# A change to a kernel

A Trainium2 kernel in raw Bass. Each change is traced through the code before it is run; then its result is given, and at the end why.

## The inputs

From the reference program:

~~~python
D_MODEL = 1024
BATCH = 1
SEQ = 256
DEPTH = 2
HEAD_DIM = 64
ATT_HEADS = (D_MODEL // 2) // HEAD_DIM
ATT_WIDTH = ATT_HEADS * HEAD_DIM
DILATED_BRANCHES = ((128, 1), (512, 4), (2048, 16))
ATT_BLOCK = 128
CONV_WIDTH = D_MODEL // 4
CONV_K = 3
GLA_HEADS = 4
GLA_VAL_WIDTH = D_MODEL // 4
GLA_KEY_WIDTH = GLA_VAL_WIDTH // 2
GLA_DV = GLA_VAL_WIDTH // GLA_HEADS
GLA_DK = GLA_KEY_WIDTH // GLA_HEADS
GLA_GATE_RANK = 16
GLA_GATE_TAU = 16.0
GLA_CHUNK = 32
MIX_WIDTH = ATT_WIDTH + CONV_WIDTH + GLA_VAL_WIDTH
IN_WIDTHS = (ATT_WIDTH, ATT_WIDTH, ATT_WIDTH,
             CONV_WIDTH, CONV_WIDTH, CONV_WIDTH,
             GLA_KEY_WIDTH, GLA_KEY_WIDTH,
             GLA_VAL_WIDTH, GLA_VAL_WIDTH,
             GLA_GATE_RANK)
IN_TOTAL = sum(IN_WIDTHS)
D_FF_DENSE = 2816
N_EXPERTS = 8
TOP_K = 2
D_FF_EXPERT = 3584
ROPE_THETA = 10000.0
EPS = 1e-6
NEG = -1e30
kernel_name = "hybrid_dilated_conv_gla_moe_trunk"
_drawn_inputs = setup_inputs
def setup_inputs(seed: int = 0) -> dict:
    key = jax.random.key(seed)
    ks = jax.random.split(key, 20)
    n_dense = (DEPTH + 1) // 2
    n_moe = DEPTH // 2
    nrm = jax.random.normal
    f32 = jnp.float32
    return {
        "x": nrm(ks[0], (BATCH, SEQ, D_MODEL), f32),
        "mix_norm": 1.0 + 0.02 * nrm(ks[1], (DEPTH, D_MODEL), f32),
        "w_in": nrm(ks[2], (DEPTH, D_MODEL, IN_TOTAL), f32) * D_MODEL ** -0.5,
        "w_gate_lr": nrm(ks[3], (DEPTH, GLA_GATE_RANK, GLA_KEY_WIDTH), f32) * GLA_GATE_RANK ** -0.5,
        "b_gate_lr": 0.1 * nrm(ks[4], (DEPTH, GLA_KEY_WIDTH), f32),
        "conv_w": nrm(ks[5], (DEPTH, CONV_K, CONV_WIDTH), f32) * CONV_K ** -0.5,
        "gla_norm": 1.0 + 0.02 * nrm(ks[6], (DEPTH, GLA_VAL_WIDTH), f32),
        "w_out": nrm(ks[7], (DEPTH, MIX_WIDTH, D_MODEL), f32) * MIX_WIDTH ** -0.5,
        "ffn_norm": 1.0 + 0.02 * nrm(ks[8], (DEPTH, D_MODEL), f32),
        "dense_w_gate": nrm(ks[9], (n_dense, D_MODEL, D_FF_DENSE), f32) * D_MODEL ** -0.5,
        "dense_w_up": nrm(ks[10], (n_dense, D_MODEL, D_FF_DENSE), f32) * D_MODEL ** -0.5,
        "dense_w_down": nrm(ks[11], (n_dense, D_FF_DENSE, D_MODEL), f32) * D_FF_DENSE ** -0.5,
        "router": nrm(ks[12], (n_moe, D_MODEL, N_EXPERTS), f32) * D_MODEL ** -0.5,
        "exp_w_gate": nrm(ks[13], (n_moe, N_EXPERTS, D_MODEL, D_FF_EXPERT), f32) * D_MODEL ** -0.5,
        "exp_w_up": nrm(ks[14], (n_moe, N_EXPERTS, D_MODEL, D_FF_EXPERT), f32) * D_MODEL ** -0.5,
        "exp_w_down": nrm(ks[15], (n_moe, N_EXPERTS, D_FF_EXPERT, D_MODEL), f32) * D_FF_EXPERT ** -0.5,
        "final_norm": 1.0 + 0.02 * nrm(ks[16], (D_MODEL,), f32),
    }
def setup_inputs(seed=0):
    import zlib
    import numpy as np
    out = dict(_drawn_inputs(seed))
    spreads = {}
    factors = {'gla_norm': 3.219, 'final_norm': 2.866}
    for name, (base, spread) in spreads.items():
        noise = np.random.default_rng([zlib.crc32(name.encode()), seed]).standard_normal(out[name].shape)
        drawn = base * np.exp(spread * noise) if base else spread * noise
        out[name] = __import__('jax').numpy.asarray(drawn.astype(out[name].dtype))
    for name, factor in factors.items():
        out[name] = (out[name] * factor).astype(out[name].dtype)
    return out
~~~

## The kernel

This version passes the check below. Parts that the changes do not touch are left out, as marked.

~~~python
from contextlib import ExitStack
import numpy as np
import concourse.bass as bass
from concourse import mybir
F32 = mybir.dt.float32
F32R = mybir.dt.float32r
I32 = mybir.dt.int32
U32 = mybir.dt.uint32
U8 = mybir.dt.uint8
ALU = mybir.AluOpType
ACT = mybir.ActivationFunctionType
AX_X = mybir.AxisListType.X
P = 128
D = 1024
SEQ = 256
# ... lines 16 to 30 left out
N_EXP = 8
F_EXP = 3584
FB = 256
UNIT = 2048
RAW = 6
SPLIT = 3
MIX_UNITS = 16
DENSE_BLOCKS = F_DENSE // FB
EXP_BLOCKS = F_EXP // FB
DENSE_UNITS = 3 * DENSE_BLOCKS
EXP_UNITS = 3 * EXP_BLOCKS
PAIRS = EXP_BLOCKS // 2
BASE_MIX = (0, MIX_UNITS + DENSE_UNITS)
BASE_DENSE = MIX_UNITS
BASE_MOE = 2 * MIX_UNITS + DENSE_UNITS
# ... lines 46 to 56 left out
C_ID, C_TRI, C_ONES, C_STRI, C_IOTA = 0, 128, 256, 384, 512
# ... lines 58 to 89 left out
    for n, half in enumerate(LEVELS[1:]):
# ... lines 91 to 95 left out
def build(nc, x, stream, w_z, w_gate, conv_w, gla_gain, gains, router, gain_t, consts, masks, out):
    with ExitStack() as ctx:
        def sb(name, shape, dt=F32):
            return ctx.enter_context(nc.sbuf_tensor(name, shape, dt))
        def sem(name):
            return ctx.enter_context(nc.semaphore(name))
        ps = ctx.enter_context(nc.psum_tensor("ps", [P, 8, 512], F32))
# ... lines 103 to 121 left out
        gate_x = sb("gate_x", [P, 2, FB])
        act_x = sb("act_x", [P, 2, FB])
        aT_hi = sb("aT_hi", [P, 2, 2, P], F32R)
        aT_lo = sb("aT_lo", [P, 2, 2, P], F32R)
# ... lines 126 to 155 left out
        ident = cst[:, C_ID:C_ID + P]
# ... lines 157 to 196 left out
        g_qk = act_x[:, :, :]
        bcum = work[:, 768:1024]
        c_gate = gate_x[:, :, :]
# ... lines 200 to 220 left out
        in_x0, in_x1, in_gain0, in_ident, in_cst, in_mask, in_small, in_gain, in_wz = (
            sem(n) for n in ("in_x0", "in_x1", "in_gain0", "in_ident", "in_cst", "in_mask", "in_small", "in_gain", "in_wz"))
        first_in, first_hi, first_lo = sem("first_in"), sem("first_hi"), sem("first_lo")
        gain_ps = sem("gain_ps")
        landed = [sem(f"landed{i}") for i in range(RAW)]
        hi_done, lo_done, unit_used = sem("hi_done"), sem("lo_done"), sem("unit_used")
        dve_chain, act_chain, pool_chain = sem("dve_chain"), sem("act_chain"), sem("pool_chain")
        sq_act, hn_done, hnT_ps, hnT_hi, hnT_lo = (sem(n) for n in ("sq_act", "hn_done", "hnT_ps", "hnT_hi", "hnT_lo"))
        gain_used, first_tile, res_done = sem("gain_used"), sem("first_tile"), sem("res_done")
        wz_h, wz_l, zT_ps, zT_cp, zl_ps = (sem(n) for n in ("wz_h", "wz_l", "zT_ps", "zT_cp", "zl_ps"))
        zlog_done, loga_done, b_ps, b_cp = (sem(n) for n in ("zlog_done", "loga_done", "b_ps", "b_cp"))
        rope_mul, rope_add, qT_ps, kT_ps, qT_cp, kT_cp = (sem(n) for n in ("rope_mul", "rope_add", "qT_ps", "kT_ps", "qT_cp", "kT_cp"))
        v_cp, f_cp, t_cp = sem("v_cp"), sem("f_cp"), sem("t_cp")
        s_ps, s_max, s_exp, pT_ps, pT_cp, att_ps, att_norm, att_T, att_hi, att_lo = (
            sem(n) for n in ("s_ps", "s_max", "s_exp", "pT_ps", "pT_cp", "att_ps", "att_norm", "att_T", "att_hi", "att_lo"))
        conv_u, conv_g, conv_out, conv_hi, conv_lo = (sem(n) for n in ("conv_u", "conv_g", "conv_out", "conv_hi", "conv_lo"))
        dec_sub, dec_exp, qe_done, ke_done, lv_ps, lv_cp, o_ps, o_sq, o_done, oT_ps, oT_hi, oT_lo = (
            sem(n) for n in ("dec_sub", "dec_exp", "qe_done", "ke_done", "lv_ps", "lv_cp", "o_ps", "o_sq", "o_done",
                             "oT_ps", "oT_hi", "oT_lo"))
        class FfnSems:
            def __init__(self, name):
                self.gu_first = sem(f"{name}_gu_first")
                self.silu = sem(f"{name}_silu")
                self.mul = sem(f"{name}_mul")
                self.aT_ps = sem(f"{name}_aT_ps")
# ... lines 246 to 251 stand in the diff
        half_aT_ps, half_aT_hi, half_aT_lo = sem("half_aT_ps"), sem("half_aT_hi"), sem("half_aT_lo")
        half_tile, row_gain, row_root, row_ready = sem("half_tile"), sem("row_gain"), sem("row_root"), sem("row_ready")
        disp_done, ga_ps, ga_act, ga_dve, gaT_ps, ga_hi, ga_lo, slot_ps, slot_cp, y_hi, y_lo = (
            sem(n) for n in ("disp_done", "ga_ps", "ga_act", "ga_dve", "gaT_ps", "ga_hi", "ga_lo", "slot_ps", "slot_cp", "y_hi", "y_lo"))
        sc_ps, sc_add = sem("sc_ps"), sem("sc_add")
        tok_out, none_set, none_out, id_ps, id_cp, ga_in, y_done, y_out, row_done, fin_in = (
            sem(n) for n in ("tok_out", "none_set", "none_out", "id_ps", "id_cp", "ga_in", "y_done", "y_out", "row_done", "fin_in"))
        end_half, end_hi, end_lo, end_ps, over_done = (sem(n) for n in ("end_half", "end_hi", "end_lo", "end_ps", "over_done"))
        fin_dve, fin_act, hg_dve, hg_pool, root_done, out_sem = (
            sem(n) for n in ("fin_dve", "fin_act", "hg_dve", "hg_pool", "root_done", "out_sem"))
        end_w_hi, end_w_lo = sem("end_w_hi"), sem("end_w_lo")
        def load_unit(sp, n, d=0, row=None):
# ... lines 264 to 266 left out
            src = stream[row] if isinstance(row, int) else stream[bass.ds(row, 1)].rearrange("a p c -> (a p) c")
            sp.dma_start(raw[:, n % RAW, :], src).then_inc(landed[n % RAW], 16)
# ... lines 269 to 279 left out
        def lo_unit(dve, n, d=0):
            dve.wait_ge(hi_done, d * RAW + (n + 1))
            nc.vector.tensor_tensor(home(n, 1), raw[:, n % RAW, :], home(n, 0).bitcast(F32),
                                    ALU.subtract).then_inc(lo_done, 1)
        PASSES = ((0, 0), (1, 0), (0, 1))
        ALL_EXP = N_EXP * EXP_UNITS // RAW
        def w(n, part, a, b):
            return home(n, part)[:, a:b]
        def used(eng, n, d=0):
            eng.wait_ge(unit_used, d * RAW + n)
        block = ctx.enter_context(nc.Block())
        @block.sync
        def _(sp):
# ... lines 293 to 306 left out
            for n in range(BASE_MIX[1] - DENSE_UNITS % RAW, BASE_MOE):
                load_unit(sp, n)
            firsts, pair = (0, 1, 3, 4), (6, 7, 9, 10, 2, 5)
            for j, at in enumerate(firsts):
                load_unit(sp, BASE_MOE + j, row=BASE_MOE + at)
            with sp.Fori(0, N_EXP * PAIRS - 1) as i:
                for j, at in enumerate(pair):
                    load_unit(sp, BASE_MOE + 4 + j, i, row=i * RAW + (BASE_MOE + at))
# ... lines 315 to 330 left out
            with sp.If(n_over > 0):
                with sp.Fori(0, n_over) as k:
                    e = sp.value_load(over_i[0:1, bass.ds(k + 1, 1)], min_val=0, max_val=N_EXP - 1)
                    d = k * EXP_LAPS + ALL_EXP
                    for j, at in enumerate(firsts):
                        load_unit(sp, BASE_MOE + j, d, row=e * EXP_UNITS + (BASE_MOE + at))
                    with sp.Fori(0, PAIRS - 1) as i:
                        for j, at in enumerate(pair):
                            load_unit(sp, BASE_MOE + 4 + j, d + i, row=e * EXP_UNITS + i * RAW + (BASE_MOE + at))
                    for j, at in enumerate((-4, -1)):
                        load_unit(sp, BASE_MOE + EXP_UNITS - 2 + j, d, row=e * EXP_UNITS + (BASE_MOE + EXP_UNITS + at))
# ... lines 342 to 347 left out
        def _(pool):
# ... lines 349 to 421 left out
            pool.wait_ge(y_out, 16 * (N_EXP - 1))
# ... lines 423 to 432 left out
        def _(act):
# ... lines 434 to 438 left out
            def copy(dst, src, scale=1.0):
                return nc.scalar.activation(dst, src, ACT.Copy, scale=scale)
# ... lines 441 to 454 left out
            def norm_first():
# ... lines 456 to 460 left out
                copy(w_hi[:, 0, 0:UNIT // 2], raw[:, 0, 0:UNIT // 2]).then_inc(first_hi, 1)
                act.wait_ge(landed[0], 16)
                copy(w_hi[:, 0, UNIT // 2:UNIT], raw[:, 0, UNIT // 2:UNIT]).then_inc(hi_done, 1)
# ... lines 464 to 468 left out
            def mixer(L):
# ... lines 470 to 474 left out
                copy(wz_hi[:, :, :], wz[:, :, :]).then_inc(wz_h, 1)
# ... lines 476 to 483 left out
                copy(zT[0:2 * RANK, :], ps[0:2 * RANK, 7, 0:SEQ]).then_inc(zT_cp, 1)
# ... lines 485 to 491 left out
                if L == 0:
                    act.wait_ge(rt_g, 1)
                    copy(rt_hi[:, :, :], rt[:, :, :]).then_inc(rt_h, 1)
                act.wait_ge(qT_ps, L + 1)
                copy(qT[:, :, :], ps[:, 4:6, :].rearrange("p b (a t) -> p (b a) t", a=2), -HD ** -0.5).then_inc(qT_cp, 1)
                split(6)
                split(7)
                used(act, n0 + 6)
                copy(v_sb[:, :, :], ps[:, 0:2, :]).then_inc(v_cp, 1)
# ... lines 501 to 508 left out
                def probsT_copy(hd):
# ... lines 510 to 512 left out
                    copy(probsT[:, hd % 2, :], ps[:, 6, 0:3 * P]).then_inc(pT_cp, 1)
                def att_copy(g):
                    act.wait_ge(att_T, 2 * L + g + 1)
                    copy(mixT_hi[:, 2 * g:2 * g + 2, :], ps[:, 4 + g, :].rearrange("p (a t) -> p a t", a=2)).then_inc(att_hi, 1)
# ... lines 517 to 532 left out
                used(act, n0 + 8)
                copy(g_qk[:, 0, :], ps[:, 2, 0:SEQ], GK ** -0.5).then_inc(f_cp, 1)
                copy(g_qk[:, 1, :], ps[:, 2, SEQ:2 * SEQ]).then_inc(f_cp, 1)
                probsT_copy(5)
                probs_exp(7)
                copy(cc[:, :, :], ps[:, 3, :].rearrange("p (f t) -> p f t", f=2)).then_inc(f_cp, 1)
# ... lines 539 to 544 left out
                used(act, n0 + 10)
                copy(c_gate, ps[:, 1, :].rearrange("p (f t) -> p f t", f=2)).then_inc(conv_g, 1)
                split(12)
                split(13)
                used(act, n0 + 12)
                copy(gvo[:, :, :], ps[:, 2:4, :]).then_inc(t_cp, 1)
                split(14)
                act.wait_ge(conv_out, L + 1)
                copy(mixT_hi[:, 4:6, :], cy[:, :, :]).then_inc(conv_hi, 1)
                act.wait_ge(t_cp, 2 * L + 1)
                nc.scalar.activation(gvo[:, :, SEQ:2 * SEQ], gvo[:, :, SEQ:2 * SEQ], ACT.Silu).then_inc(t_cp, 1)
# ... lines 556 to 559 left out
                for f in range(2):
                    copy(mixT_hi[:, 6 + f, :], ps[:, 5 + f, 0:SEQ], gg[:, L, f:f + 1]).then_inc(oT_hi, 1)
            def ffn_block(S, tiles, B, par, n, d=0):
                for t in range(tiles):
                    s = t if tiles == 2 else par
                    if t < tiles - 1:
                        act.wait_ge(S.gu_first, B + 1)
                    else:
                        used(act, n, d)
                    nc.scalar.activation(gate_x[:, s, :], ps[:, 4 + s, 0:FB], ACT.Silu,
                                         scale=rs[:, t:t + 1] if tiles == 2 else 1.0).then_inc(S.silu, 1)
            def last_block(n):
                for t in range(TT):
                    if t == 0:
                        act.wait_ge(fd.gu_first, DENSE_BLOCKS)
                    else:
                        used(act, n)
                    nc.scalar.activation(gate_x[:, t, :], ps[:, 4 + t, 0:FB], ACT.Silu, scale=rs[:, t:t + 1]).then_inc(fd.silu, 1)
                    if t == 1:
                        hi_unit(act, END_UNIT + 2)
                    act.wait_ge(half_aT_ps, t + 1)
# ... lines 581 to 590 stand in the diff
            def gather_hi(e, q, bank=2):
                for g in range(2):
                    act.wait_ge(gaT_ps, e * 2 + (g + 1))
                    copy(xT_hi[:, 4 * g:4 * g + 4, q * P:(q + 1) * P],
                         ps[:, bank + g, :].rearrange("p (k s) -> p k s", k=4)).then_inc(ga_hi, 1)
            def y_copy(e, n, d):
                used(act, n, d)
                if e:
                    act.wait_ge(y_out, 16 * e)
                copy(y_sb, ps[:, 0:2, :].rearrange("p a d -> p (a d)")).then_inc(y_done, 1)
            def expert_out(k, n, d):
                used(act, n, d)
                act.wait_ge(slot_cp, 3 * (k + 2))
# ... lines 604 to 636 stand in the diff
            normed_hi(1, 0)
            squares(1, 0)
            hi_unit(act, n0 + 1)
            hi_unit(act, n0 + 2)
# ... lines 641 to 643 left out
            ffn_block(fd, 2, 0, 0, n0 + 2)
            hi_unit(act, n0 + 3)
            with act.Fori(0, (DENSE_BLOCKS - 1) // 2 - 1) as i:
                for p in range(2):
                    B = i * 2 + p
                    m = n0 + 4 + 3 * p
                    hi_unit(act, m, i)
                    ffn_aT(fd, 2, B, p)
                    hi_unit(act, m + 1, i)
                    ffn_block(fd, 2, B + 1, 0, m, i)
# ... lines 654 to 656 left out
            ffn_aT(fd, 2, DENSE_BLOCKS - 3, 0)
            hi_unit(act, m + 1)
            ffn_block(fd, 2, DENSE_BLOCKS - 2, 0, m)
# ... lines 660 to 662 left out
            ffn_aT(fd, 2, DENSE_BLOCKS - 2, 1)
# ... lines 664 to 666 left out
            def row_scale(t):
                act.wait_ge(row_gain, t + 1)
                act.wait_ge(row_root, t + 1)
                copy(hn[:, t, :], hn[:, t, :], rs[:, t:t + 1]).then_inc(row_ready, 1)
            squares(3, 0)
            normed_hi(3, 0)
            hi_unit(act, BASE_MOE)
# ... lines 674 to 678 left out
            hi_unit(act, BASE_MOE + 1)
            row_scale(1)
            hi_unit(act, BASE_MOE + 2)
# ... lines 682 to 687 left out
            for e in range(1, N_EXP - 1):
                expert(e, e % 2, e * EXP_LAPS, True, True)
            last = N_EXP - 1
# ... lines 691 to 695 left out
            copy(ys_hi[:, 0:512], ps[:, 0, :], w_slot[:, 0:1]).then_inc(end_hi, 1)
            used(act, ALL_UNITS)
            copy(ys_hi[:, 512:D], ps[:, 1, :], w_slot[:, 0:1]).then_inc(y_hi, 1)
# ... lines 699 to 702 left out
            copy(spare[:, 0, 0:512], hg[0], rs[:, 0:1]).then_inc(fin_act, 1)
            act.wait_ge(hg_dve, 1)
            copy(spare[:, 1, 512:D], hg[1], rs[:, 1:2]).then_inc(fin_act, 1)
            with act.If(n_over > 0):
                copy(tok_hi[:, :, :], hn[:, :, :]).then_inc(tok_h, 1)
                with act.Fori(0, n_over) as k:
                    e = k + N_EXP
                    d = k * EXP_LAPS + ALL_EXP
                    hi_unit(act, BASE_MOE, d)
                    hi_unit(act, BASE_MOE + 1, d)
                    gathered(k)
                    gather_hi(e, 0)
                    hi_unit(act, BASE_MOE + 2, d)
                    first_pair(e, d)
                    expert(e, 0, d, False, False)
                    expert_out(k, BASE_MOE + EXP_UNITS, d)
# ... lines 719 to 722 left out
        def _(dve):
# ... lines 724 to 728 left out
            def rsqrt_mean(src, n, width, y):
# ... lines 730 to 786 left out
            def normed_lo(i, t, halves=(0, 1)):
                for half in halves:
                    dve.wait_ge(hnT_hi, 4 * i + 2 * t + half + 1)
                    hi = xT_hi[:, 4 * half:4 * half + 4, t * P:(t + 1) * P].bitcast(F32)
                    nc.vector.tensor_tensor(xT_lo[:, 4 * half:4 * half + 4, t * P:(t + 1) * P],
                                            ps[:, 2 * t + half, :].rearrange("p (k q) -> p k q", k=4), hi,
                                            ALU.subtract).then_inc(hnT_lo, 1)
# ... lines 794 to 807 left out
            def norm_first():
# ... lines 809 to 811 left out
                nc.vector.tensor_tensor(w_lo[:, 0, 0:UNIT // 2], raw[:, 0, 0:UNIT // 2], w_hi[:, 0, 0:UNIT // 2].bitcast(F32),
                                        ALU.subtract).then_inc(first_lo, 1)
                normed_lo(0, 0, (0,))
                dve.wait_ge(hi_done, 1)
                nc.vector.tensor_tensor(w_lo[:, 0, UNIT // 2:UNIT], raw[:, 0, UNIT // 2:UNIT],
                                        w_hi[:, 0, UNIT // 2:UNIT].bitcast(F32), ALU.subtract).then_inc(lo_done, 1)
# ... lines 818 to 834 left out
            def mixer(L):
# ... lines 836 to 840 left out
                nc.vector.tensor_tensor(wz_lo[:, :, :], wz[:, :, :], wz_hi[:, :, :].bitcast(F32), ALU.subtract).then_inc(wz_l, 1)
# ... lines 842 to 868 left out
                nc.vector.scalar_tensor_tensor(out=log_a[:, :, :], in0=zl, scalar=0.0, in1=z_log[:, :, :], op0=ALU.min,
                                               op1=ALU.subtract).then_inc(loga_done, 1)
                split(5)
                split(6)
                if L == 0:
                    dve.wait_ge(rt_h, 1)
                    nc.vector.tensor_tensor(rt_lo[:, :, :], rt[:, :, :], rt_hi[:, :, :].bitcast(F32), ALU.subtract).then_inc(rt_l, 1)
# ... lines 876 to 905 left out
                def att_rest(g):
                    dve.wait_ge(att_hi, 2 * L + g + 1)
                    nc.vector.tensor_tensor(mixT_lo[:, 2 * g:2 * g + 2, :], ps[:, 4 + g, :].rearrange("p (a t) -> p a t", a=2),
                                            mixT_hi[:, 2 * g:2 * g + 2, :].bitcast(F32), ALU.subtract).then_inc(att_lo, 1)
                def level(n):
# ... lines 911 to 914 left out
                    if n == 0:
                        m = msk[:, 7, :].unsqueeze(1).unsqueeze(1).to_broadcast([P, GH, TT, P])
                        src = ps[:, 4:8, 0:SEQ].rearrange("p h (t q) -> p h t q", t=TT)
                        nc.vector.tensor_tensor(gat[:, :, :, :], src, m, ALU.mult).then_inc(lv_cp, 1)
                    elif n == 8:
                        nc.vector.tensor_copy(gax[:, :, :], ps[:, 4:8, at:at + P]).then_inc(lv_cp, 1)
                    else:
                        half = LEVELS[n]
                        src = ps[:, 4:8, at:at + P].rearrange("p h (i j) -> p h i j", j=half)
                        dst = gat[:, :, :, :].rearrange("p h t (i s j) -> p h (t i) s j", s=2, j=half)[:, :, :, 1, :]
                        m = msk[:, n - 1, :].rearrange("p (i j) -> p i j", j=half).unsqueeze(1).to_broadcast(
                            [P, GH, P // half, half])
                        nc.vector.copy_predicated(dst, m, src).then_inc(lv_cp, 1)
# ... lines 928 to 952 left out
                used(dve, n0 + 10)
# ... lines 954 to 965 left out
                nc.vector.tensor_tensor(mixT_lo[:, 4:6, :], cy, mixT_hi[:, 4:6, :].bitcast(F32), ALU.subtract).then_inc(conv_lo, 1)
# ... lines 967 to 975 left out
                for f in range(2):
                    dve.wait_ge(oT_hi, 2 * L + f + 1)
                    nc.vector.scalar_tensor_tensor(out=mixT_lo[:, 6 + f, :], in0=ps[:, 5 + f, 0:SEQ],
                                                   scalar=gg[:, L, f:f + 1], in1=mixT_hi[:, 6 + f, :].bitcast(F32),
# ... lines 980 to 991 stand in the diff
            def last_block():
                for t in range(TT):
                    dve.wait_ge(fd.silu, (DENSE_BLOCKS - 1) * TT + t + 1)
                    scaled_up(t).then_inc(fd.mul, 1)
                    lo_unit(dve, END_UNIT + 1 + t)
                    dve.wait_ge(half_aT_hi, t + 1)
                    nc.vector.tensor_tensor(end_aT_lo[:, t, :, :], ps[:, 6, t * FB:(t + 1) * FB].rearrange("p (f q) -> p f q", f=2),
# ... lines 999 to 1011 stand in the diff
                    ins = nc.vector.tensor_scalar(disp[:, t, :], iota, 128.0 if over else 0.0, s, ALU.add, ALU.is_equal)
                ins.then_inc(disp_done, 1)
            def token_ids(e):
# ... lines 1015 to 1023 left out
            def gather_lo(e, q, halves=(0, 1), bank=2):
                for g in halves:
                    dve.wait_ge(ga_hi, e * 2 + (g + 1))
                    nc.vector.tensor_tensor(xT_lo[:, 4 * g:4 * g + 4, q * P:(q + 1) * P],
                                            ps[:, bank + g, :].rearrange("p (k s) -> p k s", k=4),
                                            xT_hi[:, 4 * g:4 * g + 4, q * P:(q + 1) * P].bitcast(F32),
                                            ALU.subtract).then_inc(ga_lo, 1)
# ... lines 1031 to 1036 left out
            def expert_out(k):
                dve.wait_ge(y_hi, k + 2)
                nc.vector.scalar_tensor_tensor(out=ys_lo[:, :], in0=ps[:, 0:2, :].rearrange("p a d -> p (a d)"),
                                               scalar=w_slot[:, 0:1], in1=ys_hi[:, :].bitcast(F32), op0=ALU.mult,
                                               op1=ALU.subtract).then_inc(y_lo, 1)
            def scatter_add(k, t):
                dve.wait_ge(sc_ps, k * 2 + (t + 3))
                for half in range(2):
                    ins = nc.vector.tensor_tensor(h[:, t, half * 512:(half + 1) * 512], h[:, t, half * 512:(half + 1) * 512],
                                                  ps[:, 2 + half, :], ALU.add)
# ... lines 1047 to 1059 stand in the diff
                        gather_lo(e + 1, 1 - q, (p - 4,))
                    if p in (2, 3, 4, 5) and not follow and k is None:
# ... lines 1062 to 1068 stand in the diff
                        rows()
                    if p == 2 and follow:
                        token_ids(e + 1)
# ... lines 1072 to 1089 stand in the diff
            lo_unit(dve, n0)
            normed_lo(1, 0)
            lo_unit(dve, n0 + 1)
            residual_gain(1, 1, n0)
# ... lines 1094 to 1099 left out
            ffn_block(fd, 2, 0, 0, n0 + 2)
            lo_unit(dve, n0 + 3)
            with dve.Fori(0, (DENSE_BLOCKS - 1) // 2 - 1) as i:
                for p in range(2):
                    B = i * 2 + p
                    m = n0 + 4 + 3 * p
                    lo_unit(dve, m, i)
                    ffn_aT(fd, 2, B, p)
                    lo_unit(dve, m + 1, i)
                    ffn_block(fd, 2, B + 1, 0, m, i)
# ... lines 1110 to 1112 left out
            ffn_aT(fd, 2, DENSE_BLOCKS - 3, 0)
            lo_unit(dve, m + 1)
            ffn_block(fd, 2, DENSE_BLOCKS - 2, 0, m)
# ... lines 1116 to 1118 left out
            ffn_aT(fd, 2, DENSE_BLOCKS - 2, 1)
# ... lines 1120 to 1123 left out
            def two_best(t):
                dve.wait_ge(lg_ps, t + 1)
                link(nc.vector.tensor_copy(lg[:, t, :], ps[:, 7 - t, N_EXP:2 * N_EXP]))
                link(nc.vector.tensor_tensor(lg[:, t, :], ps[:, 7 - t, 0:N_EXP], lg[:, t, :], ALU.add))
                link(nc.vector.max(mx8[:, t, :], lg[:, t, :]))
                ins = nc.vector.max_index(ix8[:, t, :], mx8[:, t, :], lg[:, t, :])
                nc.vector.tensor_tensor(tw[:, t, 0:1], mx8[:, t, 1:2], mx8[:, t, 0:1], ALU.subtract).then_inc(lg_exp_in, 1)
                link(ins)
                link(nc.vector.tensor_tensor(tops[:, :, t, :], iota8.unsqueeze(1).to_broadcast([P, 2, N_EXP]),
                                             ix8[:, t, 0:2].unsqueeze(2).to_broadcast([P, 2, N_EXP]), ALU.is_equal))
                nc.vector.tensor_tensor(chosen[:, t, :], top1[:, t, :], top2[:, t, :], ALU.add).then_inc(chosen_done, 1)
            def place(t):
                dve.wait_ge(chosen_done, t + 1)
                dve.wait_ge(pos_ps, t + 1)
                link(nc.vector.scalar_tensor_tensor(out=slot[:, t, :], in0=ps[:, 4 + t, 0:N_EXP], scalar=1.0, in1=chosen[:, t, :],
# ... lines 1139 to 1177 left out
            def lo_half(n, half):
                c = slice(half * UNIT // 2, (half + 1) * UNIT // 2)
                dve.wait_ge(hi_done, n + 1)
                ins = nc.vector.tensor_tensor(home(n, 1)[:, c], raw[:, n % RAW, c], home(n, 0)[:, c].bitcast(F32), ALU.subtract)
# ... lines 1182 to 1211 left out
            for half in range(2):
# ... lines 1213 to 1217 left out
                nc.vector.scalar_tensor_tensor(out=ys_lo[:, c], in0=ps[:, half, :], scalar=w_slot[:, 0:1],
                                               in1=ys_hi[:, c].bitcast(F32), op0=ALU.mult,
                                               op1=ALU.subtract).then_inc(y_lo if half else end_lo, 1)
# ... lines 1221 to 1236 left out
            with dve.If(n_over > 0):
                dve.wait_ge(tok_h, 1)
                nc.vector.tensor_tensor(tok_lo[:, :, :], hn[:, :, :], tok_hi[:, :, :].bitcast(F32), ALU.subtract).then_inc(tok_l, 1)
# ... lines 1240 to 1266 left out
        def _(pe):
# ... lines 1268 to 1331 left out
            def whole(pieces):
                for _ in pieces:
                    pass
# ... lines 1335 to 1423 left out
            def mixer(L):
# ... lines 1425 to 1476 left out
                def run(count):
                    for _ in range(count):
                        next(pieces)
# ... lines 1480 to 1509 left out
                for f in range(2):
                    for t in range(TT):
                        last = nc.tensor.transpose(ps[:, 5 + f, t * P:(t + 1) * P], cc[:, t, f * P:(f + 1) * P], ident)
                last.then_inc(oT_ps, 1)
                if L == 0:
                    run(14)
                    norm(1, 0)
                    whole(pieces)
# ... lines 1518 to 1528 left out
                whole(pieces)
# ... lines 1530 to 1538 left out
                whole(first)
                busy(2)
                whole(first_tokens(1))
            def busy(count):
                for _ in range(count):
                    nc.tensor.matmul(ps[:, 3, 0:P], ident, ident, start=True, stop=True)
            def some(pieces, count):
                for _ in range(count):
                    next(pieces)
            def prefix_first():
                pe.wait_ge(chosen_done, 1)
                nc.tensor.matmul(ps[:, 4, 0:N_EXP], stri, chosen[:, 0, :], start=True, stop=True).then_inc(pos_ps, 1)
                nc.tensor.matmul(ps[:, 5, 0:N_EXP], ones, chosen[:, 0, :], start=True, stop=False)
                nc.tensor.matmul(ps[:, 7, 16:24], ones, chosen[:, 0, :], start=True, stop=False)
            def prefix_second():
                pe.wait_ge(chosen_done, 2)
                nc.tensor.matmul(ps[:, 5, 0:N_EXP], stri, chosen[:, 1, :], start=False, stop=True).then_inc(pos_ps, 1)
                nc.tensor.matmul(ps[:, 7, 16:24], ones, chosen[:, 1, :], start=False, stop=True).then_inc(total_ps, 1)
            def first_tokens(t):
                pe.wait_ge(place_done, t + 1)
                pe.wait_ge(row_ready, t + 1)
                for half in range(2):
                    for kk in range(4):
                        k = 4 * half + kk
                        last = nc.tensor.matmul(ps[:, half, kk * P:(kk + 1) * P], hn[:, t, k * P:(k + 1) * P],
                                                disp[:, t, :].bitcast(F32), start=(t == 0 and kk == 0), stop=(t == TT - 1),
                                                skip_group_check=True)
# ... lines 1566 to 1580 stand in the diff
                                last = nc.tensor.matmul(ps[:, 4 + s, :], (xT_hi, xT_lo)[xp][:, k, x * P:(x + 1) * P],
                                                        w((n + half), wp, kk * 512, (kk + 1) * 512),
                                                        start=(k == 0 and xp == wp), stop=(k == KT - 1 and wp == 1))
                        if half == 1 and t < tiles - 1:
                            last.then_inc(S.gu_first, 1)
                    last.then_inc(unit_used, 1)
                    if half == 0:
                        yield
# ... lines 1589 to 1599 stand in the diff
                        for xp, wp in PASSES:
                            last = nc.tensor.matmul(ps[:, 2 * t + half, :], (a_hi, a_lo)[xp][:, f, :],
                                                    w(n, wp, f * D + half * 512, f * D + (half + 1) * 512),
                                                    start=(first and f == 0 and xp == wp),
                                                    stop=(final and f == 1 and wp == 1), skip_group_check=True)
                return last
            def down(S, tiles, B, par, n, d, first, final):
                unit_ready(n, d)
                pe.wait_ge(S.aT_lo, B + 1)
                for t in range(tiles):
                    s = t if tiles == 2 else par
                    last = down_tile(n, t, aT_hi[:, s], aT_lo[:, s], first, final)
                last.then_inc(unit_used, 1)
            def dense_end(n):
                B, g = DENSE_BLOCKS - 2, n - 3
                def half_aT(t):
                    pe.wait_ge(fd.mul, (DENSE_BLOCKS - 1) * TT + t + 1)
                    for f in range(2):
                        c = t * FB + f * P
                        last = nc.tensor.transpose(ps[:, 6, c:c + P], act_x[:, t, f * P:(f + 1) * P], ident)
                    last.then_inc(half_aT_ps, 1)
                for half in range(2):
                    unit_ready(g + half)
                    for t in range(TT):
                        if half == 0:
                            pe.wait_ge(fd.mul, B * TT + t + 1)
# ... lines 1626 to 1636 left out
                    if half == 0:
                        act_T(fd, 2, B, 1)
                unit_ready(n - 1)
                pe.wait_ge(fd.aT_lo, B + 1)
                down_tile(n - 1, 0, aT_hi[:, 0], aT_lo[:, 0], False, False)
# ... lines 1642 to 1645 left out
                down_tile(n - 1, 1, aT_hi[:, 1], aT_lo[:, 1], False, False).then_inc(unit_used, 1)
# ... lines 1647 to 1652 left out
                                                skip_group_check=True)
                    if half == 0:
                        norm(2, 0, (0,))
                last.then_inc(unit_used, 1)
# ... lines 1657 to 1663 stand in the diff
                            last = nc.tensor.matmul(ps[:, half, :], (aT_hi, aT_lo)[xp][:, LAST % 2, f, :],
                                                    w(n, wp, f * D + half * 512, f * D + (half + 1) * 512),
                                                    start=False, stop=(f == 1 and wp == 1), skip_group_check=True)
                    last.then_inc(unit_used if half else end_half, 1)
                for half in range(2):
# ... lines 1669 to 1672 left out
                    for t in range(TT):
                        for part, src in enumerate((ys_hi, ys_lo)):
                            last = nc.tensor.matmul(ps[:, 2 + 2 * t + half, :], slotT[:, t * P:(t + 1) * P],
                                                    src[:, half * 512:(half + 1) * 512], start=(part == 0), stop=(part == 1))
                        last.then_inc(sc_ps if half else end_ps, 1)
            def step(S, tiles, B, p, n, d, first, then_down=True):
                gu = gate_up(S, tiles, B + 1, 1 - p, n, d)
                next(gu)
                act_T(S, tiles, B, p)
                for _ in gu:
                    pass
                if then_down:
                    down(S, tiles, B, p, n + 2, d, first, False)
# ... lines 1686 to 1691 left out
            def gather(e, k):
                pe.wait_ge(disp_done, e)
                pe.wait_ge(slot_cp, k * 3 + 3)
                for half in range(2):
                    for t in range(TT):
                        for part, src in enumerate((tok_hi, tok_lo)):
                            last = nc.tensor.matmul(ps[:, 2 + half, :], disp[:, t, :], src[:, t, half * 512:(half + 1) * 512],
                                                    start=(t + part == 0), stop=(t + part == TT))
                last.then_inc(ga_ps, 1)
            def gather_T(e, k=None):
# ... lines 1702 to 1706 left out
                for half in range(2):
                    for kk in range(4):
                        last = nc.tensor.transpose(ps[:, 2 + half, kk * P:(kk + 1) * P], gath[:, half, kk * P:(kk + 1) * P],
                                                   ident)
                    last.then_inc(gaT_ps, 1)
            def slot_tables(e, col):
                for t in range(TT):
                    nc.tensor.transpose(ps[:, 2, t * P:(t + 1) * P], disp[:, t, :].bitcast(F32), ident)
# ... lines 1715 to 1719 left out
            def scatter(k, t):
# ... lines 1721 to 1725 left out
                for half in range(2):
                    for part, src in enumerate((ys_hi, ys_lo)):
                        last = nc.tensor.matmul(ps[:, 2 + half, :], slotT[:, t * P:(t + 1) * P],
                                                src[:, half * 512:(half + 1) * 512], start=(part == 0), stop=(part == 1))
# ... lines 1730 to 1750 stand in the diff
                        slot_tables(e, col)
                    if p == 3 and follow:
# ... lines 1753 to 1767 stand in the diff
                first_pair(e, d)
            pe.wait_ge(pool_chain, 1)
            pe.wait_ge(in_gain0, 16)
# ... lines 1771 to 1789 left out
            for e in range(1, N_EXP - 1):
                expert(e, e, e % 2, e * EXP_LAPS, True, True)
            last_e = N_EXP - 1
# ... lines 1793 to 1796 left out
            with pe.If(n_over > 0):
                pe.wait_ge(tok_l, 1)
                with pe.Fori(0, n_over) as k:
                    e = k + N_EXP
                    ex = pe.value_load(over_i[0:1, bass.ds(k + 1, 1)], min_val=0, max_val=N_EXP - 1)
# ... lines 1802 to 1809 left out
def lay_out(inp):
# ... lines 1811 to 1816 left out
    def ffn(g, u, d):
        nb = g.shape[1] // FB
        gu = np.stack([g.reshape(D, nb, FB), u.reshape(D, nb, FB)], 2).reshape(D, nb * 2 * FB)
        gu = by_unit(gu, 2 * FB).reshape(nb, 2, P, UNIT)
        dn = by_unit(d, D)
        out = [gu[0]]
        for b in range(1, nb):
            out += [gu[b], dn[b - 1:b]]
        return out + [dn[nb - 1:nb]]
    def by_block(g, u, d):
        nb = g.shape[1] // FB
        gu = np.stack([g.reshape(D, nb, FB), u.reshape(D, nb, FB)], 2).reshape(D, nb * 2 * FB)
        gu = by_unit(gu, 2 * FB).reshape(nb, 2, P, UNIT)
        return [np.concatenate([gu, by_unit(d, D)[:, None]], 1).reshape(nb * 3, P, UNIT)]
    order = ((0, 1536), (2304, 2560), (1792, 2048), (2048, 2304), (1536, 1792), (2560, 3072))
    units = []
    for L in range(DEPTH):
# ... lines 1834 to 1837 left out
        else:
            for e in range(N_EXP):
# ... lines 1840 to 1846 left out
    router = a["router"][0].reshape(KT, P, N_EXP).transpose(1, 0, 2)
# ... lines 1848 to 1863 left out
~~~

## The check

Each version is built for the chip and then run in the instruction-level simulator with its race detector on. The run must end, and the outputs must be finite and agree with the reference within bounds. A version can fail by a data race, a semaphore race, a deadlock, NaN or inf, wrong values, a read of memory that it has not written, or a refusal by the build. The simulator fills memory that was never written with NaN and refuses most reads of bytes that still belong to an earlier tile.

## Change 1, to the kernel above

~~~diff
--- before.py
+++ after.py
@@ -246,6 +246,7 @@
                 self.aT_hi = sem(f"{name}_aT_hi")
                 self.aT_lo = sem(f"{name}_aT_lo")
         fd, fm = FfnSems("dense"), FfnSems("moe")
+        last_hi, last_lo = sem("last_hi"), sem("last_lo")
         rt_g, rt_h, rt_l, lg_ps, lg_exp_in, lg_exp, chosen_done, pos_ps, total_ps, route_done, tok_h, tok_l = (
             sem(n) for n in ("rt_g", "rt_h", "rt_l", "lg_ps", "lg_exp_in", "lg_exp", "chosen_done", "pos_ps", "total_ps", "route_done", "tok_h", "tok_l"))
         place_done, dense_root = sem("place_done"), sem("dense_root")
@@ -581,10 +582,18 @@
                     copy(end_aT_hi[:, t, :, :], ps[:, 6, t * FB:(t + 1) * FB].rearrange("p (f q) -> p f q", f=2)).then_inc(half_aT_hi, 1)
             def ffn_aT(S, tiles, B, par):
                 act.wait_ge(S.aT_ps, B + 1)
-                if tiles == 2:
-                    copy(aT_hi[:, :, :, :], ps[:, 6 + par, :].rearrange("p (t f q) -> p t f q", t=2, f=2)).then_inc(S.aT_hi, 1)
-                else:
-                    copy(aT_hi[:, par, :, :], ps[:, 6 + par, 0:FB].rearrange("p (f q) -> p f q", f=2)).then_inc(S.aT_hi, 1)
+                copy(aT_hi[:, :, :, :], ps[:, 6 + par, :].rearrange("p (t f q) -> p t f q", t=2, f=2)).then_inc(S.aT_hi, 1)
+            def pair_silu(g, n, d):
+                used(act, n, d)
+                nc.scalar.activation(gate_x[:, :, :], ps[:, 4:6, 0:FB], ACT.Silu).then_inc(fm.silu, 1)
+            def pair_aT(g):
+                act.wait_ge(fm.aT_ps, g + 1)
+                copy(aT_hi[:, :, :, :].rearrange("p b f q -> p b (f q)"), ps[:, 6:8, 0:FB]).then_inc(fm.aT_hi, 1)
+            def last_aT(e, g, n, d):
+                act.wait_ge(fm.aT_ps, g + 1)
+                copy(aT_hi[:, 0, :, :], ps[:, 6, 0:FB].rearrange("p (f q) -> p f q", f=2)).then_inc(fm.aT_hi, 1)
+                used(act, n, d)
+                copy(aT_hi[:, 1, :, :], ps[:, 7, 0:FB].rearrange("p (f q) -> p f q", f=2)).then_inc(last_hi, 1)
             def gathered(k):
                 act.wait_ge(ga_ps, k + 1)
                 copy(gath[:, 0, :], ps[:, 2, :]).then_inc(ga_act, 1)
@@ -604,33 +613,28 @@
                 copy(ys_hi[:, :], ps[:, 0:2, :].rearrange("p a d -> p (a d)"), w_slot[:, 0:1]).then_inc(y_hi, 1)
             def expert(e, q, d, before, follow):
                 for p in range(PAIRS if follow else PAIRS - 1):
-                    B, m = e * EXP_BLOCKS + 2 * p, BASE_MOE + 4 + 6 * p
+                    g, m = e * PAIRS + p, BASE_MOE + 4 + 6 * p
                     ends = not follow and p == PAIRS - 2
                     hi_unit(act, m + 2, d)
-                    ffn_aT(fm, 1, B, 0)
-                    ffn_aT(fm, 1, B + 1, 1)
+                    pair_aT(g)
                     hi_unit(act, m + 3, d)
-                    ffn_block(fm, 1, B + 2, 0, m + 2, d)
                     hi_unit(act, m + 4, d)
                     if p == 0 and before:
                         y_copy(e - 1, m, d)
                     hi_unit(act, m + 5, d)
-                    ffn_block(fm, 1, B + 3, 1, m + 4, d)
+                    pair_silu(g + 1, m + 4, d)
                     hi_unit(act, m + 6, d)
-                    if ends:
-                        ffn_aT(fm, 1, B + 2, 0)
                     hi_unit(act, m + 7, d)
                     if ends:
-                        ffn_aT(fm, 1, B + 3, 1)
+                        last_aT(e, g + 1, m + 6, d)
                     if p == 3 and follow:
                         gather_hi(e + 1, 1 - q)
             def first_pair(e, d):
-                n, B = BASE_MOE, e * EXP_BLOCKS
+                n = BASE_MOE
                 hi_unit(act, n + 3, d)
-                ffn_block(fm, 1, B, 0, n + 2, d)
                 hi_unit(act, n + 4, d)
                 hi_unit(act, n + 5, d)
-                ffn_block(fm, 1, B + 1, 1, n + 4, d)
+                pair_silu(e * PAIRS, n + 4, d)
             mixer(0)
             n0 = BASE_DENSE
             hi_unit(act, n0)
@@ -980,12 +984,8 @@
                                                    op0=ALU.mult, op1=ALU.subtract).then_inc(oT_lo, 1)
             def ffn_block(S, tiles, B, par, n, d=0):
                 for t in range(tiles):
-                    s = t if tiles == 2 else par
                     dve.wait_ge(S.silu, B * tiles + (t + 1))
-                    if tiles == 2:
-                        scaled_up(t).then_inc(S.mul, 1)
-                    else:
-                        nc.vector.tensor_tensor(act_x[:, s, :], gate_x[:, s, :], ps[:, 4 + s, FB:2 * FB], ALU.mult).then_inc(S.mul, 1)
+                    scaled_up(t).then_inc(S.mul, 1)
             def scaled_up(t):
                 return nc.vector.scalar_tensor_tensor(out=act_x[:, t, :], in0=ps[:, 4 + t, FB:2 * FB], scalar=rs[:, t:t + 1],
                                                       in1=gate_x[:, t, :], op0=ALU.mult, op1=ALU.mult)
@@ -999,13 +999,23 @@
                                             end_aT_hi[:, t, :, :].bitcast(F32), ALU.subtract).then_inc(half_aT_lo, 1)
             def ffn_aT(S, tiles, B, par):
                 dve.wait_ge(S.aT_hi, B + 1)
-                if tiles == 2:
-                    dst, hi = aT_lo[:, :, :, :], aT_hi[:, :, :, :]
-                    src = ps[:, 6 + par, :].rearrange("p (t f q) -> p t f q", t=2, f=2)
-                else:
-                    dst, hi = aT_lo[:, par, :, :], aT_hi[:, par, :, :]
-                    src = ps[:, 6 + par, 0:FB].rearrange("p (f q) -> p f q", f=2)
-                nc.vector.tensor_tensor(dst, src, hi.bitcast(F32), ALU.subtract).then_inc(S.aT_lo, 1)
+                nc.vector.tensor_tensor(aT_lo[:, :, :, :], ps[:, 6 + par, :].rearrange("p (t f q) -> p t f q", t=2, f=2),
+                                        aT_hi[:, :, :, :].bitcast(F32), ALU.subtract).then_inc(S.aT_lo, 1)
+            def pair_mul(g):
+                dve.wait_ge(fm.silu, g + 1)
+                nc.vector.tensor_tensor(act_x[:, :, :], gate_x[:, :, :], ps[:, 4:6, FB:2 * FB], ALU.mult).then_inc(fm.mul, 1)
+            def pair_aT(g):
+                dve.wait_ge(fm.aT_hi, g + 1)
+                nc.vector.tensor_tensor(aT_lo[:, :, :, :].rearrange("p b f q -> p b (f q)"), ps[:, 6:8, 0:FB],
+                                        aT_hi[:, :, :, :].rearrange("p b f q -> p b (f q)").bitcast(F32),
+                                        ALU.subtract).then_inc(fm.aT_lo, 1)
+            def last_aT(e, g):
+                dve.wait_ge(fm.aT_hi, g + 1)
+                nc.vector.tensor_tensor(aT_lo[:, 0, :, :], ps[:, 6, 0:FB].rearrange("p (f q) -> p f q", f=2),
+                                        aT_hi[:, 0, :, :].bitcast(F32), ALU.subtract).then_inc(fm.aT_lo, 1)
+                dve.wait_ge(last_hi, e - (N_EXP - 2))
+                nc.vector.tensor_tensor(aT_lo[:, 1, :, :], ps[:, 7, 0:FB].rearrange("p (f q) -> p f q", f=2),
+                                        aT_hi[:, 1, :, :].bitcast(F32), ALU.subtract).then_inc(last_lo, 1)
             def dispatch(e, over):
                 for t in range(TT):
                     s = slot[:, t, e:e + 1] if isinstance(e, int) else slot[:, t, bass.ds(e, 1)]
@@ -1047,13 +1057,11 @@
                 ins.then_inc(sc_add, 1)
             def expert(e, q, d, follow, k=None):
                 for p in range(PAIRS if follow else PAIRS - 1):
-                    B, m = e * EXP_BLOCKS + 2 * p, BASE_MOE + 4 + 6 * p
+                    g, m = e * PAIRS + p, BASE_MOE + 4 + 6 * p
                     ends = not follow and p == PAIRS - 2
                     lo_unit(dve, m + 2, d)
-                    ffn_aT(fm, 1, B, 0)
-                    ffn_aT(fm, 1, B + 1, 1)
+                    pair_aT(g)
                     lo_unit(dve, m + 3, d)
-                    ffn_block(fm, 1, B + 2, 0, m + 2, d)
                     if p == 1 and follow:
                         dispatch(e + 1, False)
                     if p in (4, 5) and follow:
@@ -1062,7 +1070,7 @@
                         combine(*divmod(p - 2, 2))
                     lo_unit(dve, m + 4, d)
                     lo_unit(dve, m + 5, d)
-                    ffn_block(fm, 1, B + 3, 1, m + 4, d)
+                    pair_mul(g + 1)
                     if isinstance(e, int) and e == 0 and p == 0:
                         crowded()
                     if isinstance(e, int) and e == 0 and p == 1:
@@ -1072,18 +1080,15 @@
                     if p == 2 and not follow:
                         slots(k)
                     lo_unit(dve, m + 6, d)
-                    if ends:
-                        ffn_aT(fm, 1, B + 2, 0)
                     lo_unit(dve, m + 7, d)
                     if ends:
-                        ffn_aT(fm, 1, B + 3, 1)
+                        last_aT(e, g + 1)
             def first_pair(e, d):
-                n, B = BASE_MOE, e * EXP_BLOCKS
+                n = BASE_MOE
                 lo_unit(dve, n + 3, d)
-                ffn_block(fm, 1, B, 0, n + 2, d)
                 lo_unit(dve, n + 4, d)
                 lo_unit(dve, n + 5, d)
-                ffn_block(fm, 1, B + 1, 1, n + 4, d)
+                pair_mul(e * PAIRS)
             mixer(0)
             n0 = BASE_DENSE
             residual_gain(1, 0, n0)
@@ -1566,15 +1571,15 @@
                         if t == TT - 1 and kk == 3:
                             last.then_inc(gaT_ps, 1)
                         yield
-            def gate_up(S, tiles, B, par, n, d, wait_mul=True, slots_of=None, q=0):
+            def gate_up(S, tiles, B, par, n, d, slots_of=None, q=0):
                 for half in range(2):
                     if slots_of is not None:
                         pe.wait_ge(ga_lo, slots_of * 2 + (half + 1))
                     unit_ready(n + half, d)
                     for t in range(tiles):
                         s, x = (t, t) if tiles == 2 else (par, q)
-                        if half == 0 and wait_mul:
-                            pe.wait_ge(S.mul, (B - 1) * 2 + (t + 1) if tiles == 2 else B - 1)
+                        if half == 0 and tiles == 2:
+                            pe.wait_ge(S.mul, (B - 1) * 2 + (t + 1))
                         for kk in range(4):
                             k = 4 * half + kk
                             for xp, wp in PASSES:
@@ -1589,11 +1594,16 @@
             def act_T(S, tiles, B, par):
                 pe.wait_ge(S.mul, (B + 1) * tiles)
                 for t in range(tiles):
-                    s = t if tiles == 2 else par
                     for f in range(2):
                         c = t * FB + f * P
-                        last = nc.tensor.transpose(ps[:, 6 + par, c:c + P], act_x[:, s, f * P:(f + 1) * P], ident)
+                        last = nc.tensor.transpose(ps[:, 6 + par, c:c + P], act_x[:, t, f * P:(f + 1) * P], ident)
                 last.then_inc(S.aT_ps, 1)
+            def pair_T(g):
+                pe.wait_ge(fm.mul, g + 1)
+                for par in range(2):
+                    for f in range(2):
+                        last = nc.tensor.transpose(ps[:, 6 + par, f * P:(f + 1) * P], act_x[:, par, f * P:(f + 1) * P], ident)
+                last.then_inc(fm.aT_ps, 1)
             def down_tile(n, t, a_hi, a_lo, first, final, inner=(0, 1)):
                 for half in range(2):
                     for f in inner:
@@ -1657,7 +1667,7 @@
                 norm(2, 0, (1,))
             def expert_end(e, n):
                 unit_ready(n)
-                pe.wait_ge(fm.aT_lo, e * EXP_BLOCKS + EXP_BLOCKS)
+                pe.wait_ge(last_lo, 1)
                 for half in range(2):
                     for f in range(2):
                         for xp, wp in PASSES:
@@ -1730,21 +1740,18 @@
                 last.then_inc(sc_ps, 1)
             def expert(e, col, q, d, before, follow, ends=False):
                 for p in range(PAIRS):
-                    B, m = e * EXP_BLOCKS + 2 * p, BASE_MOE + 4 + 6 * p
+                    g, m = e * PAIRS + p, BASE_MOE + 4 + 6 * p
                     final = p == PAIRS - 1
                     if final and not follow:
-                        down(fm, 1, B, 0, m, d, False, False)
+                        down(fm, 1, g, 0, m, d, False, False)
                         if not ends:
-                            down(fm, 1, B + 1, 1, m + 1, d, False, True)
+                            pe.wait_ge(last_lo, e - (N_EXP - 2))
+                            down(fm, 1, g, 1, m + 1, d, False, True)
                         return
                     x = 1 - q if final else q
-                    gu = gate_up(fm, 1, B + 2, 0, m, d, slots_of=e + 1 if final else None, q=x)
-                    if p == 0 and not before:
-                        next(gu)
-                    act_T(fm, 1, B, 0)
-                    act_T(fm, 1, B + 1, 1)
-                    whole(gu)
-                    whole(gate_up(fm, 1, B + 3, 1, m + 2, d, q=x))
+                    pair_T(g)
+                    whole(gate_up(fm, 1, 0, 0, m, d, slots_of=e + 1 if final else None, q=x))
+                    whole(gate_up(fm, 1, 0, 1, m + 2, d, q=x))
                     if p == 2 and follow:
                         token_ids(e + 1)
                     if p == 2 and not follow:
@@ -1753,15 +1760,13 @@
                         gather_T(e + 1)
                     if p == 0 and before:
                         pe.wait_ge(y_done, e)
-                    down(fm, 1, B, 0, m + 4, d, p == 0, False)
+                    down(fm, 1, g, 0, m + 4, d, p == 0, False)
                     if p == PAIRS - 2 and not follow:
-                        act_T(fm, 1, B + 2, 0)
-                    down(fm, 1, B + 1, 1, m + 5, d, False, final)
-                    if p == PAIRS - 2 and not follow:
-                        act_T(fm, 1, B + 3, 1)
+                        pair_T(g + 1)
+                    down(fm, 1, g, 1, m + 5, d, False, final)
             def first_pair(e, d):
-                whole(gate_up(fm, 1, e * EXP_BLOCKS, 0, BASE_MOE, d, wait_mul=False, slots_of=e))
-                whole(gate_up(fm, 1, e * EXP_BLOCKS + 1, 1, BASE_MOE + 2, d, wait_mul=False))
+                whole(gate_up(fm, 1, 0, 0, BASE_MOE, d, slots_of=e))
+                whole(gate_up(fm, 1, 0, 1, BASE_MOE + 2, d))
             def alone(e, d, k):
                 gather(e, k)
                 gather_T(e, k)
~~~

### Trace

1. The diff, hunk by hunk.
   - Two new semaphores, `last_hi` and `last_lo`.
   - ScalarE: `ffn_aT` is reduced to the dense form. New `pair_silu` (banks 4:6 to `gate_x`), `pair_aT` (banks 6:8 to `aT_hi`) and `last_aT` (bank 6, then bank 7 after a `used`).
   - ScalarE `expert` and `first_pair`: fm counts now run per pair, `g = e * PAIRS + p`.
   - VectorE `ffn_block` and `ffn_aT`: dense only. New `pair_mul`, `pair_aT` and `last_aT`, with `expert` and `first_pair` rewired.
   - PE `gate_up`: `wait_mul` is dropped, and the `S.mul` wait stays for `tiles == 2` only. `act_T` becomes dense only; new `pair_T` writes banks 6 and 7.
   - PE `expert_end` waits `last_lo` 1. `expert` uses `g`.

2. Counts. PAIRS is 14 // 2 = 7 and EXP_UNITS is 42.
   - Expert 0: `first_pair` gives silu 1 and mul 1. Trip p=0 has g=0: `pair_T(0)` waits mul 1 and makes aT_ps 1; ScalarE waits aT_ps 1, VectorE waits aT_hi 1, and `down(fm, 1, g, ...)` waits aT_lo `B + 1` = 1.
   - `pair_silu(g + 1)` waits for nothing of its own count, and `pair_mul(1)` waits silu 2.
   - Expert 0, p=6: `pair_mul(7)` waits silu 8. That is the first pair of expert 1, whose g at p=0 is 7. The numbers join.
   - Expert 7 runs p=0..5 on ScalarE and VectorE. At p=5, g=54, so `pair_mul(55)` waits 56 and `last_aT(e, 55)` waits aT_ps 56. PE at p=6 has g=55 and waits aT_lo 56, which the first increment of VectorE `last_aT` gives.
   - Overflow k=0 has e=8: `first_pair` gives silu 57, and `pair_mul(56)` waits 57. The counts agree.

3. `last_hi` and `last_lo`. For e=7 the wait is 7 - 6 = 1, and `expert_end` waits 1. For e=8 it is 2, after the second increment. Expert 7 with `follow` false does reach `last_aT`, because `ends` is true at p=5. The register form `e - (N_EXP - 2)` is a subtraction on an expression; the old `B - 1` in `gate_up` had that form with the same register e, so the arithmetic is expressible. One increment per use, from one engine each: no ambiguous wait.

4. Does removing the mul wait let PE overwrite banks 4 and 5 early? Trip p begins `pair_T(g)`, which waits `fm.mul, g + 1`. That single VectorE instruction reads `ps[:, 4:6, FB:2 * FB]` after `dve.wait_ge(fm.silu, g + 1)`, so both readers of both banks are finished. The gate_up calls follow in the PE queue. For `first_pair` in overflow, the previous pair's mul was already waited by the `pair_T(g + 1)` at p=5. For expert 0 the old code had `wait_mul=False` there too; earlier readers in `place` precede on paths partly left out, and this guard is not altered. Closed.

5. `gate_x` and `act_x`. `pair_silu(g + 1)` waits `used(act, m + 4, d)`, so units m..m+3 are consumed. Those matmuls stand behind `pair_T(g)`, which waited mul g+1, so the old `gate_x` has been read. `pair_mul(g + 1)` rewrites `act_x` after that silu, therefore after the transposes of `pair_T(g)`: the Trainium skill's TensorE page says MATMULs start and complete in program order. Both halves of `gate_x` are written by one activation before `pair_mul` reads them.

6. `aT_hi`, `aT_lo` and banks 6 and 7 in an ordinary trip. `pair_T(g)` overwrites both banks after `down(..., g-1, 0)` waited aT_lo g, and VectorE's `pair_aT` reads both banks in the one instruction that increments it. ScalarE writes both `aT_hi` halves after aT_ps g+1, whose transposes follow `down` 0 and `down` 1 of g-1. VectorE's `aT_lo` write follows that through `aT_hi`. Ordered.

7. The suspicious place is the tail: does the early `pair_T(g + 1)` at p=5 let part 1 be overwritten while `down(fm, 1, g, 1, m + 5, ...)` still reads it?
   - Only `down` 0 (unit m+4) precedes that transpose. aT_ps therefore frees half 0, and ScalarE writes `aT_hi[:, 0]`.
   - Half 1 is written after `used(act, n, d)` with n = m+6, which requires units through m+5, that is `down` 1. VectorE's half 1 waits `last_hi`, so `aT_lo[:, 1]` is also safe.
   - Bank 7 is overwritten by that `pair_T` after the aT_lo g+1 wait of `down` 0: its reader is done.
   - The last consumers: `down(..., g, 0, m)` waits aT_lo g+2 counted from trip 5, covering half 0; `down` 1 or `expert_end` waits `last_lo`, covering half 1. `expert_end` reads index `LAST % 2`; for the last block, 13, that is 1 (the definition of LAST is not printed).
   Closed.

8. Can the order deadlock? `home` is left out; with SPLIT = 3, presumably unit n needs unit n-3 consumed.
   - Trip p: `hi_unit(m + 2)` needs units below m used, the earlier downs. Then `pair_aT(g)` needs `pair_T(g)`, needing mul g+1. VectorE issued that after `lo_unit(m - 1)`, and silu g came after gate-ups below m-2, so none of it needs a unit at or past m.
   - PE's units m+2 and m+3: `hi_unit(m + 2)` precedes `pair_aT`, `hi_unit(m + 3)` follows it, and `pair_T` stands ahead of both gate-ups on PE. No cycle.
   - `hi_unit(m + 5)` needs unit m+2 used, and `pair_silu` needs m+3. Both are gate-ups, and neither requires silu g+1.
   - First trip: the removed `next(gu)` consumed unit m before the transpose. `pair_mul(0)` needs only units n+4 and n+5 split, with units up to n+2 consumed, and silu needs n..n+3. `pair_T(0)` can proceed first.
   - Tail: `hi_unit(m + 7)` needs m+4 used, which is `down` 0, waiting aT_lo g+1 from `pair_aT(g)` already issued. `pair_T(g + 1)` needs `pair_mul(g + 1)`, issued before `lo_unit(m + 6)`. `last_aT`'s `used` needs `down` 1, whose unit m+5 was split earlier. PE then needs aT_lo g+2, given before VectorE waits `last_hi`. Closed.

9. Other events in the trips. `y_copy` stays after `hi_unit(m + 4)` and PE waits `y_done` before the first down, after all gate-ups; same relation. `gather_hi` and `gather_lo` use banks 2 and 3, and the final gate_up still waits `ga_lo`. `crowded()` follows the transposes into bank 7 in both versions, so its place relative to bank 7 does not change.

10. Legality. ScalarE and VectorE read several PSUM banks by dimension 1, within dim-0 partitions, and write SBUF. `pair_mul` has one PSUM and one SBUF input, as does VectorE `pair_aT`; the skill's limit of one PSUM tensor input holds. Shapes: `[128, 2, 256]` throughout, and `(f q)` is contiguous. The `pair_T` output stays inside one bank per transpose. Concurrent bank use: ScalarE's bank 7 read in `last_aT` may run beside VectorE's bank 6 read, which is a different bank; VectorE's bank 7 read waits `last_hi`. The semaphores created in the printed lines, about 150, are below the 256 on the core, of which some are reserved.

11. Do leftover callers break? Printed callers of `gate_up` no longer pass `wait_mul`, and dense `step` passes six positionals. Callers in the omitted PE lines 1771 to 1789 cannot be checked. Printed `ffn_block`/`ffn_aT` callers use `fd` with two tiles, the remaining form.

12. Forecast: the riskiest access is the tail's write of `aT_hi[:, 1]`, closed by `used(act, n, d)` with n = m+6, followed by `last_hi` and `last_lo`. No fault follows from the printed lines, and the remaining doubt lies in omitted callers. The version is expected to pass.

Verdict before the run: it passes the check (chance of passing: 88 in 100).

### Result

The version passed the check. It also gave the right result on a Trainium2 chip.

## Why change 1 passed

A near version failed with a data race:

~~~text
RaceCondition: Single-core race (core 0)
WRITE(aT_hi) without proper synchronization with prior op READ(aT_hi) which is PE instruction #6608, but this WRITE is only synchronized with PE instructions through #6599.
Prior Instruction I-11958 :  PE Matmult out=[dt.float32@ps_set+512:[[4096, 128], [1, 512]]] in=[dt.float32r@w_lo_set+2560:[[6144, 128], [1, 512]], dt.float32r@aT_hi_set+256:[[512, 128], [1, 128]]] start_tensor_calc=False stop_tensor_calc=False tile_size=(128, 128) tile_position=(0, 0) 
[cut]
~~~

From that version to this one (the hunks that bear on the fault; 3 others are left out):

~~~diff
--- before.py
+++ after.py
@@ -589,4 +590,9 @@
                 act.wait_ge(fm.aT_ps, g + 1)
                 copy(aT_hi[:, :, :, :].rearrange("p b f q -> p b (f q)"), ps[:, 6:8, 0:FB]).then_inc(fm.aT_hi, 1)
+            def last_aT(e, g, n, d):
+                act.wait_ge(fm.aT_ps, g + 1)
+                copy(aT_hi[:, 0, :, :], ps[:, 6, 0:FB].rearrange("p (f q) -> p f q", f=2)).then_inc(fm.aT_hi, 1)
+                used(act, n, d)
+                copy(aT_hi[:, 1, :, :], ps[:, 7, 0:FB].rearrange("p (f q) -> p f q", f=2)).then_inc(last_hi, 1)
             def gathered(k):
                 act.wait_ge(ga_ps, k + 1)
@@ -621,5 +627,5 @@
                     hi_unit(act, m + 7, d)
                     if ends:
-                        pair_aT(g + 1)
+                        last_aT(e, g + 1, m + 6, d)
                     if p == 3 and follow:
                         gather_hi(e + 1, 1 - q)
@@ -1004,4 +1010,11 @@
                                         aT_hi[:, :, :, :].rearrange("p b f q -> p b (f q)").bitcast(F32),
                                         ALU.subtract).then_inc(fm.aT_lo, 1)
+            def last_aT(e, g):
+                dve.wait_ge(fm.aT_hi, g + 1)
+                nc.vector.tensor_tensor(aT_lo[:, 0, :, :], ps[:, 6, 0:FB].rearrange("p (f q) -> p f q", f=2),
+                                        aT_hi[:, 0, :, :].bitcast(F32), ALU.subtract).then_inc(fm.aT_lo, 1)
+                dve.wait_ge(last_hi, e - (N_EXP - 2))
+                nc.vector.tensor_tensor(aT_lo[:, 1, :, :], ps[:, 7, 0:FB].rearrange("p (f q) -> p f q", f=2),
+                                        aT_hi[:, 1, :, :].bitcast(F32), ALU.subtract).then_inc(last_lo, 1)
             def dispatch(e, over):
                 for t in range(TT):
@@ -1070,5 +1083,5 @@
                     lo_unit(dve, m + 7, d)
                     if ends:
-                        pair_aT(g + 1)
+                        last_aT(e, g + 1)
             def first_pair(e, d):
                 n = BASE_MOE
~~~

The place most easily broken is the tail trip, p = 5 with `follow` false. There `pair_T(g + 1)` stands before `down(fm, 1, g, 1, m + 5, d, False, final)`, so `fm.aT_ps` reaching g + 2 says nothing about that `down`, which still reads half 1 of `aT_hi` and `aT_lo`. In `last_aT`, the line `used(act, n, d)` with n = m + 6 makes ScalarE wait for unit m + 5, that `down`, before it writes `aT_hi[:, 1, :, :]`. VectorE's half 1 waits `last_hi`, and PE's next reader waits `last_lo`.

The near version called `pair_aT(g + 1)` there and wrote both halves after `aT_ps` alone. Its message fits: the prior read starts at `aT_hi_set+256`, element 256, which is half 1, f = 0. It multiplies `w_lo` into `ps_set+512`, bank 1. In `down_tile` that is the ninth matmul, half 1, f 0, pass (0, 1), and 6599 + 9 = 6608. So #6599 is likely the last transpose of `pair_T`. The writing instruction is cut; it is likely ScalarE's `pair_aT` copy.

The deciding rule comes from code and message: a semaphore covers only instructions up to its increment. The version also gave the right result on the chip; the near version on a chip is not run.

The trace in hindsight. Step 7 decided it: it asked the question that the near version fails and closed it with `used` at m + 6, then `last_hi` and `last_lo`. The counts in steps 2 and 3 recompute correctly, and so does "about 150" semaphores, 149 by count.

Step 10 is false in "`[128, 2, 256]` throughout": the `last_aT` operands are [128, 2, 128].

At least four steps rested on unprinted lines. Step 4 let earlier readers in `place` precede on paths partly left out. Step 8 guessed the split depth with "presumably unit n needs unit n-3 consumed". Step 9 spoke of `crowded()`, whose body is left out. Step 7 took `LAST` to be block 13.

The result settles, for the simulator run, the doubts about omitted callers in step 11 and about deadlock in step 8.

To carry over. When two buffer halves' handshakes are merged into one, check at each place where the producer's signal is issued ahead of a consumer of the other half, and see that the overwrite of that half waits for a count that covers that consumer, such as its own, or one raised by a later compute instruction of its engine.
